# A change to a kernel

A Trainium2 kernel in Tile. Each change is traced through the code before it is run; then its result is given, and at the end why.

## The inputs

From the reference program:

~~~python
D_MODEL = 1024
BATCH = 1
SEQ = 1024
DEPTH = 2
CHUNK = 64
N_A = DEPTH // 2
N_B = DEPTH - N_A
GMLP_BLOCK = 128
GATE_DIM = 2 * D_MODEL
A_GROUPS = 8
A_GROUP_DIM = GATE_DIM // A_GROUPS
B_HEADS = 8
QK_NOPE = 128
QK_ROPE = 64
V_HEAD = 128
Q_LORA = 384
KV_LORA = 256
ROPE_THETA = 10000.0
Q_BLOCK = 128
D_FF = 4 * D_MODEL
EPS = 1e-6
kernel_name = "yoco_gmlp_mla_sqrelu_trunk"
_drawn_inputs = setup_inputs
def setup_inputs(seed: int = 0) -> dict:
    key = jax.random.key(seed)
    ks = jax.random.split(key, 24)
    def nrm(k, shape, fan_in, mult=1.0):
        return jax.random.normal(k, shape, jnp.float32) * (mult * fan_in ** -0.5)
    def gain(k, shape):
        return 1.0 + 0.05 * jax.random.normal(k, shape, jnp.float32)
    x = jax.random.normal(ks[0], (BATCH, SEQ, D_MODEL), jnp.float32)
    offset = jax.random.randint(ks[1], (BATCH, 1), 0, 4096, dtype=jnp.int32)
    positions = offset + jnp.arange(SEQ, dtype=jnp.int32)[None, :]
    return {
        "x": x,
        "positions": positions,
        "norm_mix_g": gain(ks[2], (DEPTH, D_MODEL)),
        "norm_mlp_g": gain(ks[3], (DEPTH, D_MODEL)),
        "a_w_in": nrm(ks[4], (N_A, D_MODEL, 2 * GATE_DIM), D_MODEL),
        "a_ln_v_g": gain(ks[5], (N_A, GATE_DIM)),
        "a_ln_v_b": 0.02 * jax.random.normal(ks[6], (N_A, GATE_DIM), jnp.float32),
        "a_w_s": nrm(ks[7], (N_A, A_GROUPS, GMLP_BLOCK, GMLP_BLOCK), GMLP_BLOCK, 0.5),
        "a_b_s": 1.0 + 0.1 * jax.random.normal(ks[8], (N_A, A_GROUPS, GMLP_BLOCK), jnp.float32),
        "a_w_out": nrm(ks[9], (N_A, GATE_DIM, D_MODEL), GATE_DIM),
        "b_w_q_a": nrm(ks[10], (N_B, D_MODEL, Q_LORA), D_MODEL),
        "b_q_norm_g": gain(ks[11], (N_B, Q_LORA)),
        "b_w_q_b": nrm(ks[12], (N_B, Q_LORA, B_HEADS * (QK_NOPE + QK_ROPE)), Q_LORA),
        "b_w_o": nrm(ks[13], (N_B, B_HEADS * V_HEAD, D_MODEL), B_HEADS * V_HEAD),
        "kv_src_norm_g": gain(ks[14], (D_MODEL,)),
        "kv_w_a": nrm(ks[15], (D_MODEL, KV_LORA + QK_ROPE), D_MODEL),
        "kv_a_norm_g": gain(ks[16], (KV_LORA,)),
        "kv_w_b": nrm(ks[17], (KV_LORA, B_HEADS * (QK_NOPE + V_HEAD)), KV_LORA),
        "mlp_w1": nrm(ks[18], (DEPTH, D_MODEL, D_FF), D_MODEL),
        "mlp_w2": nrm(ks[19], (DEPTH, D_FF, D_MODEL), D_FF, 0.5),
        "final_norm_g": gain(ks[20], (D_MODEL,)),
    }
def setup_inputs(seed=0):
    import zlib
    import numpy as np
    out = dict(_drawn_inputs(seed))
    spreads = {}
    factors = {'a_ln_v_g': 4.544,
     'a_ln_v_b': 8.0,
     'b_q_norm_g': 8.0,
     'kv_src_norm_g': 5.178,
     'kv_a_norm_g': 5.189}
    for name, (base, spread) in spreads.items():
        noise = np.random.default_rng([zlib.crc32(name.encode()), seed]).standard_normal(out[name].shape)
        drawn = base * np.exp(spread * noise) if base else spread * noise
        out[name] = __import__('jax').numpy.asarray(drawn.astype(out[name].dtype))
    for name, factor in factors.items():
        out[name] = (out[name] * factor).astype(out[name].dtype)
    return out
~~~

## The kernel

This version passes the check below. Parts that the changes do not touch are left out, as marked.

~~~python
import math
from contextlib import ExitStack
import concourse.bass as bass
import concourse.tile as tile
from concourse import mybir
from concourse.masks import make_identity
from concourse._compat import with_exitstack
F32 = mybir.dt.float32
F32R = mybir.dt.float32r
I32 = mybir.dt.int32
BF16 = mybir.dt.bfloat16
AF = mybir.ActivationFunctionType
# ... lines 13 to 16 left out
P = 128
S = 1024
D = 1024
NT = S // P
NK = D // P
GATE = 2 * D
GROUPS = 8
BLK = 128
H = 8
DN = 128
DR = 64
DV = 128
QL = 384
KVL = 256
DFF = 4 * D
EPS = 1e-6
THETA = 10000.0
CHUNK = 64
NEG = -3.0e38
N_SLOT = 31
N_W = 6
# ... lines 38 to 44 stand in the diff
    pi = Fraction(314159265358979323846264338327950288419716939937510, 10 ** 50)
    rest = 1 / (2 * pi)
    out = []
    for _ in range(n):
# ... lines 49 to 55 left out
def trunk_kernel(ctx: ExitStack, tc: tile.TileContext, ins, out):
    nc = tc.nc
    cpool = ctx.enter_context(tc.tile_pool(name="cpool", bufs=1))
    act = ctx.enter_context(tc.tile_pool(name="act", bufs=N_SLOT))
    wp = ctx.enter_context(tc.tile_pool(name="wp", bufs=N_W))
    wrp = ctx.enter_context(tc.tile_pool(name="wrp", bufs=N_WR))
    stp = ctx.enter_context(tc.tile_pool(name="stp", bufs=N_ST))
# ... lines 63 to 66 left out
    def nm(s):
        uid[0] += 1
        return f"{s}{uid[0]}"
    def slot(shape, dt, name):
        return act.tile(shape, dt, tag="s", name=nm(name))
    def wslot(shape, dt, name):
        return wp.tile(shape, dt, tag="w", name=nm(name))
    def t2(shape, name, dt=F32):
        return t2p.tile(shape, dt, tag="t2", name=nm(name))
    def ps(name):
        return psp.tile([P, 512], F32, tag="ps", name=nm(name))
    def flat(ap):
        return ap.rearrange("p a b -> p (a b)")
    tmp = t2([P, 2, P], "tmp0")
    make_identity(nc, tmp[:, 0])
    identr = cpool.tile([P, P], F32R, name="identr")
    nc.vector.tensor_copy(identr, tmp[:, 0])
    nc.vector.memset(tmp[:, 1], 1.0)
    onesr = cpool.tile([P, P], F32R, name="onesr")
# ... lines 86 to 97 stand in the diff
        ("lng", ins["a_ln_v_g"][0], 16), ("lnb", ins["a_ln_v_b"][0], 16),
        ("final", ins["final_norm_g"], 8), ("src", ins["kv_src_norm_g"], 8),
# ... lines 100 to 116 stand in the diff
    def rsqrt(dst, src, mult, n):
        xx = cpool.tile([P, 8], F32, tag="rs_x", bufs=2, name=nm("rsx"))[:, :n]
        ii = cpool.tile([P, 8], I32, tag="rs_i", bufs=2, name=nm("rsi"))[:, :n]
        aa = cpool.tile([P, 8], F32, tag="rs_a", bufs=2, name=nm("rsa"))[:, :n]
        yy = cpool.tile([P, 8], F32, tag="rs_y", bufs=2, name=nm("rsy"))[:, :n]
# ... lines 122 to 131 stand in the diff
            nc.tensor.matmul(p[:, t:t + 1], lhsT=ssq[:, (4 * j + t) * P:(4 * j + t + 1) * P], rhs=ones[:, 0:1],
                             start=True, stop=True)
        return p[:, 0:4]
    def bcast_rows(dst, col, j):
        pp = ps("bcp")
        for t in range(4):
            dg = cpool.tile([P, P], F32, tag="dg", bufs=2, name=nm("dg"))
            nc.vector.tensor_scalar(dg, ident, col[:, 4 * j + t:4 * j + t + 1], None, op0=ALU.mult)
            nc.tensor.matmul(pp[:, t * P:(t + 1) * P], lhsT=ones, rhs=dg, start=True, stop=True)
        nc.vector.tensor_copy(dst[:, j * 512:(j + 1) * 512], pp)
    def split(hi, lo, src):
        nc.scalar.copy(hi, src)
        nc.vector.tensor_tensor(lo, src, hi.bitcast(F32), op=ALU.subtract)
    def split_gain(hi, lo, src, g):
        nc.scalar.mul(hi, src, g)
        nc.vector.scalar_tensor_tensor(lo, src, g, hi.bitcast(F32), op0=ALU.mult, op1=ALU.subtract)
    PASSES = ((0, 0), (0, 1), (1, 0))
    def quarter(raw):
        q = []
        for p in range(4):
            x = slot([P, 2, 512], F32R, "xq")
# ... lines 153 to 161 stand in the diff
        return w
    def prod(o, w, xq, first):
        for p in range(4):
            for ip, (wi, xi) in enumerate(PASSES):
                nc.tensor.matmul(o, lhsT=w[:, wi, p, :], rhs=xq[p][:, xi, :],
                                 start=first and p == 0 and ip == 0, stop=p == 3 and ip == 2,
                                 skip_group_check=True)
    def load_rows(src, k_par, csl, pool=None):
        shape = [P, 4, csl.stop - csl.start]
        r = slot(shape, F32, "wr") if pool == "s" else wrp.tile(shape, F32, tag="wr", name=nm("wr"))
        nc.sync.dma_start(r, src[k_par][:, :, csl])
# ... lines 173 to 192 stand in the diff
        A11, A21, A12, A22 = R[0][:, :, lo], R[0][:, :, hi], R[1][:, :, lo], R[1][:, :, hi]
        w1 = w_piece(A11)
        S1 = stp.tile([P, 4, P], F32, tag="st", name=nm("S1"))
        nc.gpsimd.tensor_tensor(S1, A21, A22, op=ALU.add)
        S2 = stp.tile([P, 4, P], F32, tag="st", name=nm("S2"))
        nc.gpsimd.tensor_tensor(S2, S1, A11, op=ALU.subtract)
        nc.gpsimd.tensor_tensor(A21, A11, A21, op=ALU.subtract)
# ... lines 200 to 206 left out
        nc.gpsimd.tensor_tensor(S2, A12, S2, op=ALU.subtract)
# ... lines 208 to 224 left out
    h_d = [scratch(1, f"h_d{i}")[0] for i in range(4)]
    y_d = [scratch(4, f"y_d{i}") for i in range(2)]
    g_d = scratch(2, "g_d")
    o_d = scratch(1, "o_d")
    NF = DR // 2
    cosT = cpool.tile([P, NT, NF], F32, name="cosT")
    sinT = cpool.tile([P, NT, NF], F32, name="sinT")
    def rope_tables():
# ... lines 233 to 243 left out
        it = t2([P, 2, NT * NF], "rope_i", I32)
        rr = t2([P, NT * NF], "rope_r", F32R)
        ang, lo, acc, f = (fr[:, i] for i in range(4))
# ... lines 247 to 252 left out
        hi = rr.bitcast(F32)
        nc.vector.tensor_tensor(lo, ang, hi, op=ALU.subtract)
# ... lines 255 to 269 left out
        nc.vector.tensor_scalar(f, acc, 0.25, None, op0=ALU.add)
        wrap(f)
        nc.scalar.activation(flat(sinT), acc, AF.Sin, scale=2.0 * math.pi)
        nc.scalar.activation(flat(cosT), f, AF.Sin, scale=2.0 * math.pi)
    def rope(dst, src, t0, nt, nh):
        c = cosT[:, t0:t0 + nt, :].unsqueeze(2).broadcast_to([P, nt, nh, NF])
        s = sinT[:, t0:t0 + nt, :].unsqueeze(2).broadcast_to([P, nt, nh, NF])
        x1, x2 = src[:, :, :, 0:NF], src[:, :, :, NF:DR]
        for (p1, p2, op, d) in ((x1, x2, ALU.subtract, dst[:, :, :, 0:NF]), (x2, x1, ALU.add, dst[:, :, :, NF:DR])):
            tt = t2([P, 2, nt, nh, NF], "rt")
            nc.vector.tensor_tensor(tt[:, 0], p1, c, op=ALU.mult)
            nc.vector.tensor_tensor(tt[:, 1], p2, s, op=ALU.mult)
            nc.vector.tensor_tensor(d, tt[:, 0], tt[:, 1], op=op)
    ssx = cpool.tile([P, NT], F32, name="ssx")
# ... lines 284 to 321 stand in the diff
            for t in range(4):
                oo = o[t // 2][:, (t % 2) * 256:(t % 2 + 1) * 256]
                for p in range(4):
                    for ip, (wi, xi) in enumerate(((0, 0), (1, 0), (0, 1))):
# ... lines 326 to 330 left out
        def v_out(V, m, j, psum=None):
            for t in range(4):
                src = V[:, t, :] if psum is None else psum[t // 2][:, (t % 2) * 256:(t % 2 + 1) * 256]
# ... lines 334 to 346 left out
        S1 = wslot([P, 4, 256], F32, "vS1")
        nc.gpsimd.tensor_tensor(S1, R[1, 0], R[1, 1], op=ALU.add)
# ... lines 349 to 353 left out
        nc.gpsimd.tensor_tensor(S1, S1, R[0, 0], op=ALU.subtract)
# ... lines 355 to 358 left out
        nc.gpsimd.tensor_tensor(R[0, 0], R[0, 0], R[1, 0], op=ALU.subtract)
# ... lines 360 to 363 left out
        tok_prod(a, R[1, 1], X0[4], False)
        v_out(slot([P, 4, 256], F32, "V"), 1, 0, a)
        nc.gpsimd.tensor_tensor(S1, R[0, 1], S1, op=ALU.subtract)
        tok_prod(c, S1, X0[3], False)
# ... lines 368 to 373 stand in the diff
    rstd = cpool.tile([P, NT], F32, name="rstd")
    rsqrt(rstd, mv[:, :, 1], 1.0, NT)
    def spatial(g):
        wsb = cpool.tile([P, 2, P], F32, tag="wsb", bufs=2, name=nm("wsb"))
# ... lines 378 to 384 left out
        for part in range(2):
            nc.tensor.matmul(wps[:, P:2 * P], lhsT=onesr, rhs=wsT[:, part], start=part == 0, stop=part == 1)
        B2 = cpool.tile([P, 2, P], F32, tag="B2", bufs=2, name=nm("B2"))
        for m in range(2):
            nc.vector.scalar_tensor_tensor(B2[:, m, :], wps[:, P:2 * P], gain("lnb", 2 * g + m), wsb[:, 1],
                                           op0=ALU.mult, op1=ALU.add)
# ... lines 391 to 397 stand in the diff
        V = []
        for j in range(2):
            v = slot([P, 4, 256], F32, "V")
            nc.sync.dma_start(v, v_d[g, j])
# ... lines 402 to 405 left out
        def gate(m, j, u, in_psum):
            sl = slice(j * 512, (j + 1) * 512)
            if in_psum:
                src, u = u, t2([P, 512], "u")
# ... lines 410 to 416 left out
            for t in range(4):
                for ip, (vi, wi) in enumerate(PASSES):
                    nc.tensor.matmul(pv[:, t * P:(t + 1) * P], lhsT=vh[:, vi, t, :], rhs=wsT[:, wi, :],
                                     start=ip == 0, stop=ip == 2)
            sv = t2([P, 4, P], "sv")
# ... lines 422 to 442 stand in the diff
            def loadB(i, j):
                B[i, j] = []
                for pp in range(2):
# ... lines 446 to 513 stand in the diff
        if (i, p) == (0, 0):
            nc.scalar.activation(ssq[:, sl], hn, AF.Square)
        else:
            sq = t2([P, 512], "sq")
            nc.scalar.activation(sq, hn, AF.Square)
            nc.gpsimd.tensor_tensor(ssq[:, sl], ssq[:, sl], sq, op=ALU.add)
    def collector(gname):
        ssq = cpool.tile([P, S], F32, tag="ssq", name=nm("ssq"))
        order = {}
        def after(i, j, p, hn, x):
            if gname is None:
                nc.scalar.copy(x, hn)
            else:
                nc.scalar.mul(x, hn, gain(gname, 2 * p + i))
            first = order.setdefault(j, (i, p))
# ... lines 529 to 642 stand in the diff
                    t = 2 * q + t2_
# ... lines 644 to 662 stand in the diff
        w = [stp.tile(shape, F32R, tag="st", name=nm(name)) for _ in range(2)]
        split(w[0], w[1], r)
        return w
    def project(w, T, name):
        res = []
        for j in range(2):
            o = ps(name + "p")
            for k in range(len(T)):
                for ip, (wi, xi) in enumerate(PASSES):
                    nc.tensor.matmul(o, lhsT=w[wi][:, k, :], rhs=T[k][j][:, xi, :],
                                     start=k == 0 and ip == 0, stop=k == len(T) - 1 and ip == 2)
            x = slot([P, 2, 512], F32R, name)
# ... lines 675 to 684 stand in the diff
            for i in range(2):
                t = 2 * tp + i
                for k in range(2):
                    for ip, (wi, xi) in enumerate(((0, 0), (1, 0), (0, 1))):
                        nc.tensor.matmul(o[:, i * 256:(i + 1) * 256],
                                         lhsT=ckvT[k][t // 4][:, xi, (t % 4) * P:(t % 4 + 1) * P], rhs=flat(wv[k][wi]),
                                         start=k == 0 and ip == 0, stop=k == 1 and ip == 2)
            v = slot([P, 2, 2, 2 * DV], F32R, "vt")
# ... lines 693 to 707 stand in the diff
            ti = slice((i % 4) * P, (i % 4 + 1) * P)
            qp = qh[:, i * P:(i + 1) * P]
            ql = qt[i // 4]
            ops = [(ql[:, 0, ti], kt, 0), (ql[:, 0, ti], kt, 1), (ql[:, 1, ti], kt, 0), (qp, kpe, 0), (qp, kpe, 1)]
# ... lines 712 to 723 left out
            pr = wrp.tile([P, S], F32, tag="wr", name=nm("prob"))
            for c, n in chunks:
                nc.scalar.activation(pr[:, c * 512:c * 512 + n], sc[c][:, 0:n], AF.Exp, bias=mx[:, 2:3], scale=scale,
                                     accum_out=mx[:, 3 + c:4 + c])
            if len(chunks) > 1:
                nc.vector.tensor_tensor(mx[:, 3:4], mx[:, 3:4], mx[:, 4:5], op=ALU.add)
# ... lines 730 to 741 stand in the diff
            blocks = [(0, 0), (0, 1), (1, 0), (1, 1)] if g < jp else [(0, 0), (0, 1), (1, 1)]
            for n, (b, ii) in enumerate(blocks):
                kb = 2 * g + b
                nc.tensor.transpose(pt[:, n * P:(n + 1) * P], prob[ii][:, kb * P:(kb + 1) * P], ident)
            n = len(blocks) * P
# ... lines 747 to 752 stand in the diff
            c0 = 256 * (kb % 2)
            for ip, (vi, pi) in enumerate(PASSES):
                nc.tensor.matmul(po[:, q0:256], lhsT=vt[kb // 2][:, vi, kb % 2, vsl],
                                 rhs=PT[kb // 2][:, pi, c0:c0 + 256 - q0],
# ... lines 757 to 759 left out
        of = ofs[h, jp // 2]
        nc.scalar.copy(of[0][:, (jp % 2) * 256:(jp % 2 + 1) * 256], po[:, :256])
        of[1] += 1
# ... lines 763 to 790 stand in the diff
    count = [0, 0]
    def after4(i, j, p, hn, x):
        nc.scalar.mul(x, hn, gain("final", 2 * p + i))
        pt = ps("fin")
# ... lines 795 to 801 left out
        if count[j] == NK:
            rj = rf4[:, 4 * j:4 * j + 4]
# ... lines 804 to 832 left out
~~~

## The check

Each version is built for the chip and then run in the instruction-level simulator with its race detector on. The run must end, and the outputs must be finite and agree with the reference within bounds. A version can fail by a data race, a semaphore race, a deadlock, NaN or inf, wrong values, a read of memory that it has not written, or a refusal by the build. The simulator fills memory that was never written with NaN and refuses most reads of bytes that still belong to an earlier tile. Tile gives a tile its slot at its first write; tiles of one tag take their slots in the order in which the code first writes them, while other ready work may be reordered; a deadlock over slots is found when the kernel is built. The race detector takes semaphore waits and drains, with what follows from them, as order. Queue order serves between TensorE's matmuls and transposes, except in the row-tile case below; on another engine it does not order a compute instruction's write after an earlier compute instruction's read, whatever the distance. It also counts as data races, when nothing orders them, two engines on one PSUM bank and 32-partition quadrant, reads included; two matmuls from different row tiles of one tiling mode into one bank and quadrant; and two Pool instructions in which different Q7 cores both read or both write the same 16 partitions, the cores being counted from each operand's start partition. A wait on an engine's compute instruction covers its earlier compute instructions. Most reads of SBUF or PSUM bytes last written under another tensor's name are refused, padding included.

## Change 1, to the kernel above

~~~diff
--- before.py
+++ after.py
@@ -38,7 +38,6 @@
 N_WR = 4
 N_ST = 4
 N_T2 = 7
-JP_ORDER = (0, 1, 2, 3)
 def _inv_2pi_pieces(n):
     import numpy as np
     from fractions import Fraction
@@ -86,12 +85,6 @@
     nc.vector.tensor_copy(onesr, tmp[:, 1])
     ident = identr.bitcast(F32)
     ones = onesr.bitcast(F32)
-    xin = ins["x"].rearrange("o (t p) d -> (o t) p d", p=P)
-    xt = []
-    for t in range(4):
-        xx = slot([P, D], F32, "x")
-        nc.sync.dma_start(xx, xin[t])
-        xt.append(xx)
     rows = [
         ("mix0", ins["norm_mix_g"][0], 8), ("mix1", ins["norm_mix_g"][1], 8),
         ("mlp0", ins["norm_mlp_g"][0], 8), ("mlp1", ins["norm_mlp_g"][1], 8),
@@ -100,17 +93,28 @@
         ("qn", ins["b_q_norm_g"][0], 3), ("kvn", ins["kv_a_norm_g"], 2),
     ]
     nrow = sum(n for _, _, n in rows)
-    grow = t2([nrow, P], "grow")
+    gT = cpool.tile([P, nrow], F32, name="gT")
     gcol = {}
     r0 = 0
     for name, ap, n in rows:
-        nc.scalar.dma_start(grow[r0:r0 + n, :], ap.rearrange("(r p) -> r p", p=P))
         gcol[name] = r0
         r0 += n
-    gT = cpool.tile([P, nrow], F32, name="gT")
-    gps = ps("gps")
-    nc.tensor.transpose(gps[:, :nrow], grow, ident[:nrow, :nrow])
-    nc.vector.tensor_copy(gT, gps[:, :nrow])
+    def load_gains(part):
+        grow = t2([nrow, P], "grow")
+        n0 = n1 = gcol[part[0][0]]
+        for name, ap, n in part:
+            nc.scalar.dma_start(grow[n1 - n0:n1 - n0 + n, :], ap.rearrange("(r p) -> r p", p=P))
+            n1 += n
+        gps = ps("gps")
+        nc.tensor.transpose(gps[:, :n1 - n0], grow[:n1 - n0], ident[:n1 - n0, :n1 - n0])
+        nc.vector.tensor_copy(gT[:, n0:n1], gps[:, :n1 - n0])
+    xin = ins["x"].rearrange("o (t p) d -> (o t) p d", p=P)
+    xt = []
+    for t in range(4):
+        xx = slot([P, D], F32, "x")
+        nc.sync.dma_start(xx, xin[t])
+        xt.append(xx)
+    load_gains(rows[:1])
     def gain(name, k):
         c = gcol[name] + k
         return gT[:, c:c + 1]
@@ -122,10 +126,10 @@
         nc.vector.tensor_scalar(xx, src, mult, EPS, op0=ALU.mult, op1=ALU.add)
         nc.vector.tensor_scalar(ii, xx.bitcast(I32), 1, None, op0=ALU.logical_shift_right)
         nc.vector.tensor_scalar(yy.bitcast(I32), ii, -1.0, float(0x5F3759DF), op0=ALU.mult, op1=ALU.add)
-        for it in range(4):
+        for it in range(3):
             nc.vector.scalar_tensor_tensor(aa, yy, -0.5, xx, op0=ALU.mult, op1=ALU.mult)
             nc.vector.tensor_tensor(aa, aa, yy, op=ALU.mult)
-            nc.vector.scalar_tensor_tensor(dst if it == 3 else yy, aa, 1.5, yy, op0=ALU.add, op1=ALU.mult)
+            nc.vector.scalar_tensor_tensor(dst if it == 2 else yy, aa, 1.5, yy, op0=ALU.add, op1=ALU.mult)
     def tok_sums(ssq, j, name):
         p = ps(name)
         for t in range(4):
@@ -153,9 +157,9 @@
             split(x[:, 0], x[:, 1], raw[p // 2][:, p % 2])
             q.append(x)
         return q
-    def tsum(dst, a, b, op):
-        for x, y, z in zip(dst, a, b):
-            nc.vector.tensor_tensor(flat(x), flat(y), flat(z), op=op)
+    def tsum(dst, a, b, op, engines=None):
+        for x, y, z, e in zip(dst, a, b, engines or (nc.vector, nc.vector)):
+            e.tensor_tensor(flat(x), flat(y), flat(z), op=op)
     def w_piece(src):
         w = wslot([P, 2, 4, P], F32R, "w")
         split(w[:, 0], w[:, 1], src)
@@ -173,20 +177,32 @@
         return r
     def by_parity(w):
         return w.rearrange("(p i q) c -> i q p c", i=2, q=P)
-    def resident(raw, flip):
-        B = {(a, b): raw[(a ^ flip, b ^ flip)] for a in range(2) for b in range(2)}
-        X = {1: quarter(B[0, 0])}
-        tsum(B[0, 0], B[0, 1], B[0, 0], ALU.subtract)
-        X[5] = quarter(B[0, 0])
-        tsum(B[0, 0], B[1, 1], B[0, 0], ALU.subtract)
-        X[6] = quarter(B[0, 0])
-        X[3] = quarter(B[1, 1])
-        tsum(B[0, 1], B[1, 1], B[0, 1], ALU.subtract)
-        X[7] = quarter(B[0, 1])
-        X[2] = quarter(B[1, 0])
-        tsum(B[0, 0], B[1, 0], B[0, 0], ALU.subtract)
-        X[4] = quarter(B[0, 0])
-        return X
+    TENG = (nc.vector, nc.gpsimd)
+    class Resident:
+        def __init__(self, raw, flip):
+            self.raw, self.flip = raw, flip
+            self.B, self.X = None, {}
+        def __getitem__(self, n):
+            f, raw = self.flip, self.raw
+            if n not in self.X:
+                if n in (1, 2, 3):
+                    self.X[n] = quarter(raw[{1: (f, f), 2: (1 - f, f), 3: (1 - f, 1 - f)}[n]])
+                    return self.X[n]
+                if self.B is None:
+                    self.B = {(a, b): raw[(a ^ f, b ^ f)] for a in range(2) for b in range(2)}
+                B = self.B
+                if n == 5:
+                    T1 = [slot([P, 2, 512], F32, "T1") for _ in range(2)]
+                    tsum(T1, B[0, 1], B[0, 0], ALU.subtract, TENG)
+                    B[0, 0] = T1
+                elif n == 6:
+                    tsum(B[0, 0], B[1, 1], B[0, 0], ALU.subtract, TENG)
+                elif n == 7:
+                    tsum(B[0, 1], B[1, 1], B[0, 1], ALU.subtract, TENG)
+                elif n == 4:
+                    tsum(B[0, 0], B[1, 0], B[0, 0], ALU.subtract, TENG)
+                self.X[n] = quarter(B[0, 1] if n == 7 else B[0, 0])
+            return self.X[n]
     def pair_block(X, R, finish):
         lo, hi = slice(0, P), slice(P, 2 * P)
         a, c = ps("a"), ps("c")
@@ -284,38 +300,56 @@
     rx = cpool.tile([P, NT], F32, name="rx")
     rbc = cpool.tile([P, S], F32, tag="rbc", name="rbc_u")
     raw0 = {}
-    for j in range(2):
-        if j == 1:
-            xt = []
-            for t in range(4, NT):
-                xx = slot([P, D], F32, "x")
-                nc.sync.dma_start(xx, xin[t])
-                xt.append(xx)
+    def x_half(j, xt):
         for i in range(2):
             raw0[i, j] = [slot([P, 2, 512], F32, "xr") for _ in range(2)]
             for pp in range(2):
-                hr = slot([P, 2, 512], F32, "hr")
                 for p2 in range(2):
                     k = 2 * (2 * pp + p2) + i
                     pt = ps("xtp")
                     for t in range(4):
                         nc.tensor.transpose(pt[:, t * P:(t + 1) * P], xt[t][:, k * P:(k + 1) * P], ident)
-                    nc.scalar.mul(raw0[i, j][pp][:, p2], pt, gain("mix0", k))
-                    nc.vector.tensor_copy(hr[:, p2], pt)
-                nc.scalar.dma_start(h_d[0][i, j, pp], hr)
+                    if p2 == 0:
+                        nc.scalar.copy(raw0[i, j][pp][:, p2], pt)
+                    else:
+                        nc.vector.tensor_copy(raw0[i, j][pp][:, p2], pt)
+    def x_keep(j):
+        for i in range(2):
+            for pp in range(2):
+                nc.sync.dma_start(h_d[0][i, j, pp], raw0[i, j][pp])
+    def x_norm(j, xt):
         for t in range(4):
             junk = t2([P, D], "junk", BF16)
             nc.scalar.activation(junk, xt[t], AF.Square, accum_out=ssx[:, 4 * j + t:4 * j + t + 1])
         rsqrt(rx[:, 4 * j:4 * j + 4], ssx[:, 4 * j:4 * j + 4], 1.0 / D, 4)
-        bcast_rows(rbc, rx, j)
-    X0 = resident(raw0, 0)
     w_in = by_parity(ins["a_w_in"][0])
+    def in_rows(a, csl):
+        r = load_rows(w_in, a, csl)
+        g = gT[:, gcol["mix0"] + a:gcol["mix0"] + 8:2].unsqueeze(2).broadcast_to([P, 4, 256])
+        nc.gpsimd.tensor_tensor(r, r, g, op=ALU.mult)
+        return r
+    def v_rows(g2, m, a):
+        c0 = GATE + g2 * 512 + m * 256
+        return in_rows(a, slice(c0, c0 + 256))
+    R_v = {(m, a): v_rows(0, m, a) for a, m in ((0, 0), (1, 0))}
+    xt2 = []
+    for t in range(4, NT):
+        xx = slot([P, D], F32, "x")
+        nc.sync.dma_start(xx, xin[t])
+        xt2.append(xx)
+    R_v.update({(m, a): v_rows(0, m, a) for a, m in ((0, 1), (1, 1))})
+    x_half(0, xt)
+    X0 = Resident(raw0, 0)
+    X0[1], X0[2]
+    x_keep(0)
+    x_half(1, xt2)
+    x_keep(1)
+    x_norm(0, xt)
+    x_norm(1, xt2)
     v_d = dpool.tile([GROUPS, 2, P, 4, 256], F32, name="v_d")
     stats = cpool.tile([P, NT, GROUPS, 6], F32, name="stats")
     for g2 in range(GROUPS // 2):
-        c0 = GATE + g2 * 512
-        R = {(m, a): load_rows(w_in, a, slice(c0 + m * 256, c0 + (m + 1) * 256))
-             for a, m in ((0, 0), (1, 0), (0, 1), (1, 1))}
+        R = R_v if g2 == 0 else {(m, a): v_rows(g2, m, a) for a, m in ((0, 0), (1, 0), (0, 1), (1, 1))}
         def tok_prod(o, src, xq, first):
             w = [wslot([P, 4, 256], F32R, "wv") for _ in range(2)]
             split(w[0], w[1], src)
@@ -368,6 +402,10 @@
         for q in range(2):
             nc.vector.tensor_tensor(V12[:, 2 * q:2 * q + 2], bank(c[q]), V12[:, 2 * q:2 * q + 2], op=ALU.add)
         v_out(V12, 0, 1)
+        if g2 == 0:
+            load_gains(rows[1:])
+    for j in range(2):
+        bcast_rows(rbc, rx, j)
     mv = cpool.tile([P, NT, 2], F32, name="mv")
     for t in range(NT):
         nc.vector.bn_aggr(mv[:, t, :], stats[:, t].rearrange("p g s -> p (g s)"))
@@ -391,7 +429,7 @@
         return wsT, B2
     spat = [spatial(0)]
     for g in range(GROUPS):
-        R = [load_rows(w_in, a, slice(g * 256, (g + 1) * 256)) for a in range(2)]
+        R = [in_rows(a, slice(g * 256, (g + 1) * 256)) for a in range(2)]
         wsT, B2 = spat.pop(0)
         if g + 1 < GROUPS:
             spat.append(spatial(g + 1))
@@ -422,21 +460,18 @@
             nc.vector.scalar_tensor_tensor(
                 sv, pv.rearrange("p (a b) -> p a b", b=P), gain("lng", 2 * g + m),
                 B2[:, m, :].unsqueeze(1).broadcast_to([P, 4, P]), op0=ALU.mult, op1=ALU.add)
-            nc.gpsimd.tensor_tensor(u, u, flat(sv), op=ALU.mult)
+            nc.vector.tensor_tensor(u, u, flat(sv), op=ALU.mult)
             nc.scalar.dma_start(g_d[g // 4, m, j, g % 4 // 2][:, g % 2], u)
         pair_block(X0, R, gate)
-    def down(y, nch, wsrc, hprev, hnext, scale_bc, after):
+    def down(y, nch, wsrc, hprev, hnext, after, order=(1, 2, 5, 6, 7, 4, 3)):
         acc = {(i, j): [slot([P, 2, 512], F32, "acc") for _ in range(2)] for i in range(2) for j in range(2)}
-        def fin(i, j, p):
-            x = acc[i, j][p // 2][:, p % 2]
-            if scale_bc is not None:
-                nc.vector.tensor_tensor(x, x, scale_bc[:, j * 512:(j + 1) * 512], op=ALU.mult)
-            hn = t2([P, 512], "hn")
-            nc.sync.dma_start(hn, hprev[i, j, p // 2][:, p % 2])
-            nc.vector.tensor_tensor(hn, hn, x, op=ALU.add)
-            if hnext is not None:
-                nc.scalar.dma_start(hnext[i, j, p // 2][:, p % 2], hn)
-            after(i, j, p, hn, x)
+        waiting = []
+        def load_acc(i, j):
+            for pp in range(2):
+                nc.sync.dma_start(acc[i, j][pp], hprev[i, j, pp])
+        def flush():
+            while waiting:
+                after(*waiting.pop(0))
         for ch in range(nch):
             wk = by_parity(wsrc[ch * 1024:(ch + 1) * 1024])
             B, R = {}, []
@@ -446,68 +481,74 @@
                     r = slot([P, 2, 512], F32, "yr")
                     nc.sync.dma_start(r, y[ch, i, j, pp])
                     B[i, j].append(r)
+            def loadR(m):
+                R.append([load_rows(wk, a, slice(m * 256, (m + 1) * 256), "s" if m >= 2 else None) for a in range(2)])
             loadB(0, 0)
-            R.append([load_rows(wk, a, slice(0, 256)) for a in range(2)])
-            loadB(1, 0)
-            for m in range(1, 4):
-                R.append([load_rows(wk, a, slice(m * 256, (m + 1) * 256), "s" if m >= 2 else None) for a in range(2)])
-            loadB(0, 1)
+            loadR(0)
+            if ch == 0:
+                load_acc(0, 0)
+            loadR(1)
+            loadB(*((1, 0) if order[1] == 2 else (0, 1)))
+            loadR(2)
+            loadR(3)
+            if ch == 0:
+                load_acc(1, 1)
+                load_acc(0, 1)
+            loadB(*((0, 1) if order[1] == 2 else (1, 0)))
             loadB(1, 1)
+            if ch == 0:
+                load_acc(1, 0)
             lo, hi = slice(0, P), slice(P, 2 * P)
             a = [ps("da") for _ in range(4)]
             def put(i, j, m, src, last):
                 x = acc[i, j][m // 2][:, m % 2]
-                if ch == 0 and (i, j, m) not in seen:
-                    nc.scalar.copy(x, src)
-                    seen.add((i, j, m))
+                flush()
+                if last and ch == nch - 1:
+                    hn = t2([P, 512], "hn")
+                    nc.vector.tensor_tensor(hn, src, x, op=ALU.add)
+                    if hnext is not None:
+                        nc.scalar.dma_start(hnext[i, j, m // 2][:, m % 2], hn)
+                    waiting.append((i, j, m, hn, x))
                 else:
                     nc.vector.tensor_tensor(x, src, x, op=ALU.add)
-                if last and ch == nch - 1:
-                    fin(i, j, m)
-            if ch == 0:
-                seen = set()
-            xq = quarter(B[0, 0])
-            for m in range(4):
-                prod(a[m], w_piece(R[m][0][:, :, lo]), xq, True)
-                put(0, 0, m, a[m], False)
-            xq = quarter(B[1, 0])
-            for m in range(4):
-                b = ps("db")
-                prod(b, w_piece(R[m][1][:, :, lo]), xq, True)
-                put(0, 0, m, b, True)
-            tsum(B[0, 0], B[0, 1], B[0, 0], ALU.subtract)
-            xq = quarter(B[0, 0])
-            for m in range(4):
-                A11, A21, A12, A22 = R[m][0][:, :, lo], R[m][0][:, :, hi], R[m][1][:, :, lo], R[m][1][:, :, hi]
-                S1 = stp.tile([P, 4, P], F32, tag="st", name=nm("S1"))
-                nc.gpsimd.tensor_tensor(S1, A21, A22, op=ALU.add)
-                nc.gpsimd.tensor_tensor(A21, A11, A21, op=ALU.subtract)
-                nc.gpsimd.tensor_tensor(A11, S1, A11, op=ALU.subtract)
-                nc.gpsimd.tensor_tensor(A12, A12, A11, op=ALU.subtract)
-                c = ps("dc")
-                prod(c, w_piece(S1), xq, True)
-                put(1, 1, m, c, False)
-                put(0, 1, m, c, False)
-            tsum(B[0, 0], B[1, 1], B[0, 0], ALU.subtract)
-            xq = quarter(B[0, 0])
-            for m in range(4):
-                prod(a[m], w_piece(R[m][0][:, :, lo]), xq, False)
-                put(0, 1, m, a[m], False)
-            tsum(B[0, 1], B[1, 1], B[0, 1], ALU.subtract)
-            xq = quarter(B[0, 1])
-            for m in range(4):
-                prod(a[m], w_piece(R[m][0][:, :, hi]), xq, False)
-                put(1, 1, m, a[m], True)
-            tsum(B[1, 0], B[1, 0], B[0, 0], ALU.subtract)
-            xq = quarter(B[1, 0])
-            for m in range(4):
-                prod(a[m], w_piece(R[m][1][:, :, hi]), xq, False)
-                put(1, 0, m, a[m], True)
-            xq = quarter(B[1, 1])
-            for m in range(4):
-                c = ps("dc")
-                prod(c, w_piece(R[m][1][:, :, lo]), xq, True)
-                put(0, 1, m, c, True)
+            for n in order:
+                if n == 5:
+                    tsum(B[0, 0], B[0, 1], B[0, 0], ALU.subtract)
+                elif n == 6:
+                    tsum(B[0, 0], B[1, 1], B[0, 0], ALU.subtract)
+                elif n == 7:
+                    tsum(B[0, 1], B[1, 1], B[0, 1], ALU.subtract)
+                elif n == 4:
+                    tsum(B[1, 0], B[1, 0], B[0, 0], ALU.subtract)
+                xq = quarter(B[{2: (1, 0), 7: (0, 1), 4: (1, 0), 3: (1, 1)}.get(n, (0, 0))])
+                for m in range(4):
+                    A11, A21, A12, A22 = R[m][0][:, :, lo], R[m][0][:, :, hi], R[m][1][:, :, lo], R[m][1][:, :, hi]
+                    if n == 5:
+                        S1 = stp.tile([P, 4, P], F32, tag="st", name=nm("S1"))
+                        nc.gpsimd.tensor_tensor(S1, A21, A22, op=ALU.add)
+                        nc.gpsimd.tensor_tensor(A21, A11, A21, op=ALU.subtract)
+                        nc.gpsimd.tensor_tensor(A11, S1, A11, op=ALU.subtract)
+                    elif n == 3:
+                        nc.gpsimd.tensor_tensor(A12, A12, A11, op=ALU.subtract)
+                    w = w_piece({1: A11, 2: A12, 6: A11, 7: A21, 4: A22, 3: A12}.get(n) if n != 5 else S1)
+                    o = a[m] if n in (1, 6, 7, 4) else ps("dc")
+                    prod(o, w, xq, n not in (6, 7, 4))
+                    if n == 1:
+                        put(0, 0, m, o, False)
+                    elif n == 2:
+                        put(0, 0, m, o, True)
+                    elif n == 5:
+                        put(1, 1, m, o, False)
+                        put(0, 1, m, o, False)
+                    elif n == 6:
+                        put(0, 1, m, o, False)
+                    elif n == 7:
+                        put(1, 1, m, o, True)
+                    elif n == 4:
+                        put(1, 0, m, o, True)
+                    else:
+                        put(0, 1, m, o, True)
+        flush()
         return acc
     def squares(ssq, i, j, p, hn):
         sl = slice(j * 512, (j + 1) * 512)
@@ -529,114 +570,132 @@
             squares(ssq, *((0, j, 0) if first == (i, p) else (1, j, 1)), hn)
         return ssq, after
     ssq1, after1 = collector("mlp0")
-    raw1 = down(g_d, 2, ins["a_w_out"][0], h_d[0], h_d[1], None, after1)
+    raw1 = down(g_d, 2, ins["a_w_out"][0], h_d[0], h_d[1], after1)
     def mlp(l, raw, ssq, hprev, hnext, after):
         w1 = by_parity(ins["mlp_w1"][l])
-        X = resident(raw, 1)
-        rb = None
+        X = Resident(raw, 1)
+        r2 = cpool.tile([P, NT], F32, tag="r2", bufs=1, name=nm("r2"))
+        rb = cpool.tile([P, S], F32, tag="rbc", name=nm("rbc"))
         for f in range(DFF // 256):
             R = [load_rows(w1, a ^ 1, slice(f * 256, (f + 1) * 256)) for a in range(2)]
             def relu2(m, b, z, in_psum):
                 j = b ^ 1
-                if in_psum:
-                    src, z = z, t2([P, 512], "y")
-                    nc.scalar.activation(z, src, AF.Relu)
-                    nc.scalar.activation(z, z, AF.Square)
-                else:
-                    nc.vector.scalar_tensor_tensor(z, z, 0.0, z, op0=ALU.max, op1=ALU.mult)
-                nc.scalar.dma_start(y_d[l][f // 4, m, j, f % 4 // 2][:, f % 2], z)
+                rj = rb[:, j * 512:(j + 1) * 512]
+                if f == 0 and (m, b) == (0, 1):
+                    for q in range(2):
+                        rq = r2[:, 4 * q:4 * q + 4]
+                        nc.vector.tensor_scalar(rq, tok_sums(ssq, q, "tsum"), 1.0 / D, EPS, op0=ALU.mult, op1=ALU.add)
+                        nc.vector.reciprocal(rq, rq)
+                        bcast_rows(rb, r2, q)
+                y = t2([P, 512], "y")
+                nc.vector.tensor_tensor(y, z, rj, op=ALU.mult)
+                nc.vector.scalar_tensor_tensor(y, z, 0.0, y, op0=ALU.max, op1=ALU.mult)
+                nc.scalar.dma_start(y_d[l][f // 4, m, j, f % 4 // 2][:, f % 2], y)
             pair_block(X, R, relu2)
-            if f == 0:
-                r2 = cpool.tile([P, NT], F32, tag="r2", bufs=1, name=nm("r2"))
-                rb = cpool.tile([P, S], F32, tag="rbc", name=nm("rbc"))
-                for j in range(2):
-                    rj = r2[:, 4 * j:4 * j + 4]
-                    nc.vector.tensor_scalar(rj, tok_sums(ssq, j, "tsum"), 1.0 / D, EPS, op0=ALU.mult, op1=ALU.add)
-                    nc.vector.reciprocal(rj, rj)
-                    bcast_rows(rb, r2, j)
-        return down(y_d[l], 4, ins["mlp_w2"][l], hprev, hnext, rb, after)
+        return down(y_d[l], 4, ins["mlp_w2"][l], hprev, hnext, after)
+    rope_tables()
     ssq2, after2 = collector(None)
     raw2 = mlp(0, raw1, ssq1, h_d[1], h_d[2], after2)
-    rope_tables()
     rh = cpool.tile([P, NT], F32, name="rh")
     X2 = {}
-    for j in range(2):
-        rsqrt(rh[:, 4 * j:4 * j + 4], tok_sums(ssq2, j, "sums2"), 1.0 / D, 4)
-        for i in range(2):
-            X2[i, j] = quarter(raw2[i, j])
-    def latent(wsrc, gname, cols, nlat, tag):
-        wt = []
-        for k in range(NK):
-            r = t2([P, cols], tag + "wr")
-            nc.sync.dma_start(r, wsrc[k * P:(k + 1) * P, :])
-            w = slot([P, 2, cols], F32R, tag + "w")
-            split_gain(w[:, 0], w[:, 1], r, gain(gname, k))
-            wt.append(w)
-        raw = [slot([P, 2, cols], F32, tag + "raw") for _ in range(NT // 2)]
-        ss = cpool.tile([P, NT], F32, name=tag + "ss")
-        rl = cpool.tile([P, NT], F32, name=tag + "rl")
-        for t in range(NT):
-            j, tt = t // 4, t % 4
-            o = ps("lps")[:, :cols]
+    class Latent:
+        def __init__(self, wsrc, gname, cols, nlat, gn, tag, place):
+            self.cols, self.nlat, self.gn, self.tag = cols, nlat, gn, tag
+            self.wt = []
             for k in range(NK):
-                for ip, (wi, xi) in enumerate(((0, 0), (1, 0), (0, 1))):
-                    nc.tensor.matmul(o, lhsT=X2[k % 2, j][k // 2][:, xi, tt * P:(tt + 1) * P], rhs=wt[k][:, wi, :],
-                                     start=k == 0 and ip == 0, stop=k == NK - 1 and ip == 2)
-            rr = raw[t // 2][:, t % 2, :]
-            nc.scalar.mul(rr, o, rh[:, t:t + 1])
-            junk = t2([P, QL], "junk")
-            nc.scalar.activation(junk[:, :nlat], rr[:, :nlat], AF.Square, accum_out=ss[:, t:t + 1])
-            if tt == 3:
-                rsqrt(rl[:, 4 * j:4 * j + 4], ss[:, 4 * j:4 * j + 4], 1.0 / nlat, 4)
-        return raw, rl
-    def latent_T(raw, rl, nlat, gn, tag):
-        T = [[None, None] for _ in range(nlat // P)]
-        for j in range(2):
+                r = t2([P, cols], tag + "wr")
+                nc.sync.dma_start(r, wsrc[k * P:(k + 1) * P, :])
+                w = {"wr": lambda: wrp.tile([P, 2, cols], F32R, tag="wr", name=nm("wl")),
+                     "w": lambda: wslot([P, 2, cols], F32R, "wl"),
+                     "s": lambda: slot([P, 2, cols], F32R, "wl")}[place[k]]()
+                split_gain(w[:, 0], w[:, 1], r, gain(gname, k))
+                self.wt.append(w)
+            self.ss = cpool.tile([P, NT], F32, name=tag + "ss")
+            self.rl = cpool.tile([P, NT], F32, name=tag + "rl")
+            self.raw = {}
+            self.T = [[None, None] for _ in range(nlat // P)]
+        def rows(self, j):
+            cols, nlat = self.cols, self.nlat
+            for tt in range(4):
+                t = 4 * j + tt
+                if tt % 2 == 0:
+                    self.raw[t // 2] = slot([P, 2, cols], F32, self.tag + "raw")
+                o = ps("lps")[:, :cols]
+                for k in range(NK):
+                    for ip, (wi, xi) in enumerate(((0, 0), (1, 0), (0, 1))):
+                        nc.tensor.matmul(o, lhsT=X2[k % 2, j][k // 2][:, xi, tt * P:(tt + 1) * P],
+                                         rhs=self.wt[k][:, wi, :],
+                                         start=k == 0 and ip == 0, stop=k == NK - 1 and ip == 2)
+                rr = self.raw[t // 2][:, t % 2, :]
+                nc.scalar.mul(rr, o, rh[:, t:t + 1])
+                junk = t2([P, QL], "junk")
+                nc.scalar.activation(junk[:, :nlat], rr[:, :nlat], AF.Square, accum_out=self.ss[:, t:t + 1])
+        def finish(self, j):
+            nlat = self.nlat
+            rsqrt(self.rl[:, 4 * j:4 * j + 4], self.ss[:, 4 * j:4 * j + 4], 1.0 / nlat, 4)
             for t in range(4 * j, 4 * j + 4):
-                rr = raw[t // 2][:, t % 2, :nlat]
-                nc.vector.tensor_scalar(rr, rr, rl[:, t:t + 1], None, op0=ALU.mult)
+                rr = self.raw[t // 2][:, t % 2, :nlat]
+                nc.vector.tensor_scalar(rr, rr, self.rl[:, t:t + 1], None, op0=ALU.mult)
             for k in range(nlat // P):
                 pt = ps("ltp")
                 for t in range(4):
                     tb = 4 * j + t
-                    nc.tensor.transpose(pt[:, t * P:(t + 1) * P], raw[tb // 2][:, tb % 2, k * P:(k + 1) * P], ident)
-                T[k][j] = slot([P, 2, 512], F32R, tag + "T")
-                split_gain(T[k][j][:, 0], T[k][j][:, 1], pt, gain(gn, k))
-        return T
-    kvraw, kvrl = latent(ins["kv_w_a"], "src", KVL + DR, KVL, "kv")
-    qraw, qrl = latent(ins["b_w_q_a"][0], "mix1", QL, QL, "q")
-    ckvT = latent_T(kvraw, kvrl, KVL, "kvn", "kv")
+                    nc.tensor.transpose(pt[:, t * P:(t + 1) * P], self.raw[tb // 2][:, tb % 2, k * P:(k + 1) * P], ident)
+                self.T[k][j] = x = slot([P, 2, 512], F32R, self.tag + "T")
+                split_gain(x[:, 0], x[:, 1], pt, gain(self.gn, k))
     kpe = []
-    for j in range(2):
+    def rope_key(raw, j):
         kr = t2([P, 4, 1, DR], "kr")
         for q in range(2):
-            rope(kr[:, 2 * q:2 * q + 2], kvraw[2 * j + q][:, :, KVL:KVL + DR].unsqueeze(2), 4 * j + 2 * q, 2, 1)
+            rope(kr[:, 2 * q:2 * q + 2], raw[2 * j + q][:, :, KVL:KVL + DR].unsqueeze(2), 4 * j + 2 * q, 2, 1)
         kh = t2([P, 4, 2, DR], "kh", F32R)
         kl = t2([P, 4, 2, DR], "kl", F32R)
         for d in range(2):
             nc.vector.tensor_copy(kh[:, :, d, :], kr[:, :, 0, :])
             nc.vector.tensor_tensor(kl[:, :, d, :], kr[:, :, 0, :], kh[:, :, d, :].bitcast(F32), op=ALU.subtract)
+        return kh, kl
+    def rope_key_T(kx):
         kp = slot([P, 2, 512], F32R, "kpe")
-        for part, kx in ((0, kh), (1, kl)):
+        for part in range(2):
             pt = ps("kpt")
             for i in range(4):
-                nc.tensor.transpose(pt[:, i * P:(i + 1) * P].bitcast(F32R), flat(kx[:, i]), identr)
+                nc.tensor.transpose(pt[:, i * P:(i + 1) * P].bitcast(F32R), flat(kx[part][:, i]), identr)
             nc.vector.tensor_copy(kp[:, part], pt)
         kpe.append(kp)
-    cqT = latent_T(qraw, qrl, QL, "qn", "q")
+    kv = Latent(ins["kv_w_a"], "src", KVL + DR, KVL, "kvn", "kv", ["wr"] * 4 + ["w"] * 4)
+    for i in range(2):
+        X2[i, 0] = quarter(raw2[i, 0])
+    rsqrt(rh[:, 0:4], tok_sums(ssq2, 0, "sums2"), 1.0 / D, 4)
+    kv.rows(0)
+    lq = Latent(ins["b_w_q_a"][0], "mix1", QL, QL, "qn", "q", ["w"] * 2 + ["s"] * 6)
+    for i in range(2):
+        X2[i, 1] = quarter(raw2[i, 1])
+    lq.rows(0)
+    rsqrt(rh[:, 4:8], tok_sums(ssq2, 1, "sums2"), 1.0 / D, 4)
+    kv.rows(1)
+    kx = rope_key(kv.raw, 0)
+    kv.finish(0)
+    rope_key_T(kx)
+    lq.rows(1)
+    kx = rope_key(kv.raw, 1)
+    kv.finish(1)
+    rope_key_T(kx)
+    lq.finish(0)
+    ckvT, cqT = kv.T, lq.T
     wqb = ins["b_w_q_b"][0].rearrange("(k p) (h c) -> p k h c", p=P, c=DN + DR)
     wkvb = ins["kv_w_b"].rearrange("(k p) (h c) -> p k h c", p=P, c=DN + DV)
-    def rope_queries(hh):
-        w = []
-        for k in range(3):
-            r = t2([P, 4, DR], "wqr")
-            nc.sync.dma_start(r, wqb[:, k, 4 * hh:4 * hh + 4, DN:DN + DR])
-            ww = t2([P, 2, 4 * DR], "wqp", F32R)
-            split(ww[:, 0], ww[:, 1], flat(r))
-            w.append(ww)
-        qpe = [slot([P, S], F32R, "qpe") for _ in range(4)]
-        for j in range(2):
-            qq = []
+    class RopeQueries:
+        def __init__(self, hh):
+            self.w = []
+            for k in range(3):
+                r = t2([P, 4, DR], "wqr")
+                nc.sync.dma_start(r, wqb[:, k, 4 * hh:4 * hh + 4, DN:DN + DR])
+                ww = stp.tile([P, 2, 4 * DR], F32R, tag="st", name=nm("wqp"))
+                split(ww[:, 0], ww[:, 1], flat(r))
+                self.w.append(ww)
+            self.out = [slot([P, S], F32R, "qpe") for _ in range(4)]
+        def rotate(self, j):
+            self.qq = []
             for q in range(2):
                 o = ps("qpps")
                 for t2_ in range(2):
@@ -644,19 +703,19 @@
                     for k in range(3):
                         for ip, (wi, xi) in enumerate(((0, 0), (1, 0), (0, 1))):
                             nc.tensor.matmul(o[:, t2_ * 256:(t2_ + 1) * 256], lhsT=cqT[k][j][:, xi, t * P:(t + 1) * P],
-                                             rhs=w[k][:, wi, :], start=k == 0 and ip == 0, stop=k == 2 and ip == 2)
+                                             rhs=self.w[k][:, wi, :], start=k == 0 and ip == 0, stop=k == 2 and ip == 2)
                 rot = t2([P, 2, 4, DR], "rot")
                 rope(rot, o.rearrange("p (a b c) -> p a b c", a=2, b=4), 4 * j + 2 * q, 2, 4)
                 qx = slot([P, 2, 4, 2, DR], F32R, "qx")
                 for t2_ in range(2):
                     split(qx[:, t2_, :, 0, :], qx[:, t2_, :, 1, :], rot[:, t2_])
-                qq.append(qx)
+                self.qq.append(qx)
+        def turn(self, j):
             for h in range(4):
                 pt = ps("qpt")
                 for t in range(4):
-                    nc.tensor.transpose(pt[:, t * P:(t + 1) * P].bitcast(F32R), flat(qq[t // 2][:, t % 2, h]), identr)
-                nc.vector.tensor_copy(qpe[h][:, j * 512:(j + 1) * 512], pt)
-        return qpe
+                    nc.tensor.transpose(pt[:, t * P:(t + 1) * P].bitcast(F32R), flat(self.qq[t // 2][:, t % 2, h]), identr)
+                nc.vector.tensor_copy(self.out[h][:, j * 512:(j + 1) * 512], pt)
     def small_w(src, shape, name):
         r = t2(shape, name + "r")
         nc.sync.dma_start(r, src)
@@ -675,10 +734,9 @@
             split(x[:, 0], x[:, 1], o)
             res.append(x)
         return res
-    def values(hp):
-        wv = []
-        for k in range(2):
-            wv.append(small_w(wkvb[:, k, 2 * hp:2 * hp + 2, DN:DN + DV], [P, 2, DV], "wv"))
+    def values_w(hp):
+        return [small_w(wkvb[:, k, 2 * hp:2 * hp + 2, DN:DN + DV], [P, 2, DV], "wv") for k in range(2)]
+    def values(wv):
         vt = []
         for tp in range(NT // 2):
             o = ps("vvps")
@@ -693,15 +751,14 @@
             split(v[:, 0], v[:, 1], o.rearrange("p (a b) -> p a b", b=256))
             vt.append(v)
         return vt
-    def keys(h):
-        return project(small_w(wkvb[:, :, h, 0:DN], [P, 2, DN], "wk"), ckvT, "kt")
-    def queries(h):
-        return project(small_w(wqb[:, :, h, 0:DN], [P, 3, DN], "wq"), cqT, "qt")
+    def keys_w(h):
+        return small_w(wkvb[:, :, h, 0:DN], [P, 2, DN], "wk")
+    def queries_w(h):
+        return small_w(wqb[:, :, h, 0:DN], [P, 3, DN], "wq")
     scale = float(DN + DR) ** -0.5
-    def scores(h, jp):
+    def scores(h, jp, prob, half):
         kt, qt, qh = kts[h], qts[h], qpe[h]
-        prob = []
-        for i in (2 * jp, 2 * jp + 1):
+        for i in (2 * jp + half,):
             nk = (i + 1) * P
             chunks = [(c, min(512, nk - c * 512)) for c in range((nk + 511) // 512)]
             sc = [ps("sc") for _ in chunks]
@@ -730,12 +787,8 @@
             nc.vector.reciprocal(mx[:, 5:6], mx[:, 3:4])
             nc.vector.tensor_scalar(pr[:, :nk], pr[:, :nk], mx[:, 5:6], None, op0=ALU.mult)
             prob.append(pr)
-        return prob
     ofs = {}
-    def mix(h, jp, prob):
-        vt = vts[h // 2]
-        nkb = 2 * jp + 2
-        vsl = slice((h % 2) * DV, (h % 2 + 1) * DV)
+    def turn(jp, prob):
         PT = []
         for g in range(jp + 1):
             pt = ps("ptp")
@@ -747,6 +800,11 @@
             x = wslot([P, 2, 512], F32R, "PT")
             split(x[:, 0, :n], x[:, 1, :n], pt[:, :n])
             PT.append(x)
+        return PT
+    def mix(h, jp, PT):
+        vt = vts[h // 2]
+        nkb = 2 * jp + 2
+        vsl = slice((h % 2) * DV, (h % 2 + 1) * DV)
         po = ps("po")
         for kb in range(nkb):
             q0 = P if kb == nkb - 1 else 0
@@ -763,28 +821,57 @@
         if of[1] == 2:
             nc.scalar.dma_start(o_d[0, h % 2, jp // 2, h // 4][:, h // 2 % 2], of[0])
     kts, qts, vts, qpe = {}, {}, {}, []
-    vts[0] = values(0)
-    kts[0] = keys(0)
-    qpe += rope_queries(0)
-    qts[0] = queries(0)
-    steps = [(h, jp) for h in range(H) for jp in JP_ORDER]
-    prob = {steps[0]: scores(*steps[0])}
+    vts[0] = values(values_w(0))
+    kts[0] = project(keys_w(0), ckvT, "kt")
+    lq.finish(1)
+    rq = RopeQueries(0)
+    qpe += rq.out
+    rq.rotate(0)
+    kts[1] = project(keys_w(1), ckvT, "kt")
+    rq.turn(0)
+    rq.rotate(1)
+    qts[0] = project(queries_w(0), cqT, "qt")
+    rq.turn(1)
+    steps = [(h, jp) for h in range(H) for jp in range(NT // 2)]
+    prob = {st: [] for st in steps}
+    scores(*steps[0], prob[steps[0]], 0)
+    scores(*steps[0], prob[steps[0]], 1)
+    w = {}
     for n, (h, jp) in enumerate(steps):
         at = n % 4
-        if n + 1 < len(steps):
-            prob[steps[n + 1]] = scores(*steps[n + 1])
-        mix(h, jp, prob.pop((h, jp)))
+        nxt = steps[n + 1] if n + 1 < len(steps) else None
+        if nxt:
+            scores(*nxt, prob[nxt], 0)
+        PT = turn(jp, prob.pop((h, jp)))
+        if nxt:
+            scores(*nxt, prob[nxt], 1)
+        mix(h, jp, PT)
         if h + 1 < H:
             if at == 0:
-                kts[h + 1] = keys(h + 1)
-                if h == 2:
-                    qpe += rope_queries(1)
-            if at == 1:
-                qts[h + 1] = queries(h + 1)
+                if h > 0:
+                    w["k"] = keys_w(h + 1)
+                w["q"] = queries_w(h + 1)
+            elif at == 1:
+                if h > 0:
+                    kts[h + 1] = project(w["k"], ckvT, "kt")
                 if h % 2 == 1:
-                    vts[h // 2 + 1] = values(h // 2 + 1)
+                    w["v"] = values_w(h // 2 + 1)
+            elif at == 2:
+                qts[h + 1] = project(w["q"], cqT, "qt")
+                if h % 2 == 1:
+                    vts[h // 2 + 1] = values(w["v"])
+        if h == 1 and at == 3:
+            rq = RopeQueries(1)
+            qpe += rq.out
+            rq.rotate(0)
+        elif h == 2 and at == 1:
+            rq.turn(0)
+        elif h == 2 and at == 3:
+            rq.rotate(1)
+        elif h == 3 and at == 0:
+            rq.turn(1)
     ssq3, after3 = collector("mlp1")
-    raw3 = down(o_d, 1, ins["b_w_o"][0], h_d[2], h_d[3], None, after3)
+    raw3 = down(o_d, 1, ins["b_w_o"][0], h_d[2], h_d[3], after3, (1, 5, 2, 6, 7, 4, 3))
     ot = {}
     ssq4 = cpool.tile([P, S], F32, tag="ssq", name="ssq4")
     rf4 = cpool.tile([P, NT], F32, name="rf4")
~~~

### Trace

1. Hunks in order.
- `JP_ORDER` goes; `steps` uses `range(NT // 2)`.
- Gains load in two parts, `rows[:1]` early and `rows[1:]` after g2=0; `gT`, tags "t2", "ps".
- `rsqrt` runs 3 Newton steps.
- `tsum` takes engines; lazy `Resident` with a new `T1` pair in tag "s", half on GpSimd.
- x front: `raw0` unscaled and stored to `h_d[0]`; "mix0" multiplies the weight rows on GpSimd; `xt2` loaded early; `bcast_rows(rbc...)` after the v loop.
- Gate multiply moves to VectorE.
- `down`: `acc` preloaded from `hprev`, deferred `after`, product `order`.
- `mlp`: the 1/rms² factor moves into `relu2`; `rope_tables()` earlier.
- `Latent`, `RopeQueries` classes; weights in "wr", "w", "s", "st".
- Attention: scores by half, `turn` split from `mix`, new schedule.

2. Gains. "mix0" is columns 0..7, written before `in_rows`. For a=1 the slice `1:8:2` gives columns 1,3,5,7; `by_parity` row is p·256+i·128+q, so k=2p+i, matching. The rest are read from `spatial(0)` onwards, after `load_gains(rows[1:])`. That call moves 8+8+8+16+16+8+8+3+2=77 rows, reads `grow[:77]` only, and `mv` follows. The GpSimd multiply has `r` and `g` in SBUF, both from partition 0. Closed.

3. `rsqrt`. The initial error is about 3.4e-2; e→1.5e² gives 1.8e-3, 4.6e-6, 3e-11. Three steps reach fp32.

4. Tag "s" at the front, 31 slots. `xt` 4, `xt2` 4, `raw0[*,0]` 4 =12. X[1], X[2] add 8; `xt` stays live until `x_norm(0)`. `raw0[*,1]` 4 gives 24. `x_norm` frees 8, `raw0[1,0]` frees 2 after `x_keep(0)`: 14 (X1, X2, three raw pairs). Five quarters remain, each adding 4. In the order 5,6,7,4,3: `T1` +2, `raw0[0,0]` −2, X5 18, X6 22, X7 26−2=24, and so on towards 28 plus V tiles.

5. Is `Resident` right for every request order? With n=4: `tsum(B[0, 0], B[1, 0], B[0, 0])` reads `raw[(1^f, f)]` and needs T2 in `B[0,0]`, so 5 and 6 must come first. Step 4 is corrected: `B[1,0]` is held in `self.B` and read at n=4, so those 2 slots stay; the base is 16. The printed v-loop uses `R[1,1]` with `X0[4]` after the S1, S2, S3 updates (products 5, 6, 7), then `X0[3]`. Counts: X5 20, X6 24, X7 28−2=26, X4 30−2=28, X3 32−2. At X3, tiles p=0,1 read `raw[0]`, whose release frees one slot: 28+2=30, −1, +2=31, −1=30, of which `T1` was wrongly kept.

6. Recount. `T1` dies once X4 is quartered. Before X4: X1,2,5,6,7 =20, `T1` 2, `B[1,0]` 2, `B[1,1]` 2 =26. The `tsum` frees `B[1,0]`: 24. X4 adds 4 and frees `T1`: 26. X3 adds 4 and frees `B[1,1]`: 28, peak 29. Now V tiles held across these points. U2=P1+P6 sits in bank `a`; V12 must be copied before P7 is added, so V12 is live from product 6 until `v_out(V12, 0, 1)` after X3. V11 and V22 are output and freed. During X3: 26+V12=27, p0 28, p1 29, −1, p2 29, p3 30. One slot is left, and the tile of `v_out(slot([P, 4, 256], F32, "V"), 1, 0, a)`, first written before X3, holds it until its store ends. The lines allocating V11, V12 and V22 are left out.

7. Values of X. X[1] is quartered before n=5, and n=5 writes to fresh `T1`, leaving `raw0[0,0]` intact for `x_keep(0)`. n=7 overwrites `raw0[0,1]` after `x_keep(1)` reads it; Tile tracks that write after read. In `mlp`, `self.B` is built at the first of 5..7, when all four raw pairs exist. `X0[1], X0[2]` touch only `raw[(0,0)]`, `raw[(1,0)]`, written by `x_half(0)`.

8. Tag "wr", 4 slots. `R_v` takes all four before the v loop; their readers need only X0, which needs no "wr" slot. `x_keep` on the sync queue is written after those loads and, for its data, waits on PSUM copies only. No cycle.

9. `down`. `acc` 8, B 8, R[2], R[3] 4, `xq` 4, next quarter up to 4: 28, as before except `acc` is written earlier. At entry from `pair_block`, X tiles (28) free as the last block finishes, which needs no slot from `down`. `load_acc` writes all of `acc` before any `put`. Sums: (0,0)=h+P1+P2; (1,1)=h+P5+(P1+P6+P7); (0,1)=h+P5+(P1+P6)+P3; (1,0)=h+P1+P6+P7+P4 with B[1,0]−T2 carrying the sign. The A12 update moved to n=3 uses A11=S2, unchanged since n=5, so order (1,5,2,...) reads original A12 at n=2; `B[1,0]` is untouched until n=4. `after` overwrites `x` after `hn` read it; `waiting` holds one `hn` at a time, and the last `flush()` empties it. Banks: four `a` plus "dc", plus `pt` in `after4`; within 8.

10. `relu2`. max(z,0)·(z·r2)=relu(z)²·r2, a per-token factor, so it commutes with w2. `rb` must be written before its first read: is (m,b)=(0,1) the first `finish` call? The finish order of `pair_block` is left out. With `X[2]`, `X[1]` available, (0,0) would be a natural first finish; banks `a`, `c` are allocated first, and P1 stays in `a` for later accumulation. The edited `relu2` always takes a fresh `y`, and each VectorE op has at most one PSUM input. This read stays open on unprinted lines. `rb` shares tag "rbc" with `rbc_u`, dead after the gate loop.

11. Latents. kv weights: 4 "wr", 4 "w"; lq takes the other 2 "w" of 6, and 6 "s". Count "s": `raw2` 8, X2[*,0] +8−4=12, kv raw 14, lq weights 20, X2[*,1] +8−4 =24 (peak near 26), lq raw 26, X2[*,0] freed 18, kv raw 20. Ample. `rh[:,0:4]` is written before `kv.rows(0)`, `rh[:,4:8]` before `kv.rows(1)`. `rope_key` reads columns 256..319, `finish` scales 0..255.

12. Tag "st", 4 slots. `values_w` takes 4, freed by `values`. `RopeQueries(0)` holds 3 until `rotate(1)`, yet `keys_w(1)` needs 2 ("w = [stp.tile(...) for _ in range(2)]") before it. Written order: wqp×3, `rotate(0)`, wk hi takes slot 4, wk lo needs a fifth. wk hi frees only after `project`, which needs wk lo (`PASSES` (1,0)); the wqp tiles free only after `rotate(1)`. Can `rotate(1)` run early? It needs `ps("qpps")`, `rot` in "t2" and `qx` in "s". Tiles of one tag are first written in code order, so its "ps" tiles follow the `ktp` tiles of `project(keys_w(1))`. `ktp` j=0 is first written by pass (0,0) with wk hi only, as is j=1, so both can be written. Next come the four `qpt` of `turn(0)`, each copied out and freed, then `qpps`: possible. In "s", `qx` of `rotate(1)` follows the "kt" tiles, whose first write `split(x[:,0], x[:,1], o)` needs the finished product. The last wqp readers are the matmuls, though: both `qpps` banks can fill without `qx`. `ktp` j=1 does not block either: its `start` matmul is free of j=0, a different tile. So a reordering path exists: 2 `ktp` + `qpt` + 2 `qpps` banks fit in 8.

13. The later loop: from (h=1, at=3) to (h=2, at=3) wqp holds 3 slots, while h=2 at=0 writes `keys_w(3)` and `queries_w(3)`, 4 tiles. wk lo waits for `rotate(1)` at (2, at=3). Its `qpps` follow in "ps" order the tiles of steps at=1, 2, including `ktp` 2 and `qtp` 2. `qtp`'s first matmul reads wq hi, an "st" tile written after wk lo. So wq hi waits on wk lo, wk lo on wqp release, that on `qpps`, `qpps` on `qtp`, `qtp` on wq hi: a closed cycle from printed lines and `N_ST = 4`.

14. Weighing. The "st" cycle of step 13 holds on every schedule and is found at build, ahead of the open `rb` read. A deadlock is expected.

Verdict before the run: it deadlocks (chance of passing: 8 in 100).

### Result

The version deadlocked.

~~~text
DeadlockException: Deadlock detected!
Tile wk1925_12706 (needed by I-12708, InstTensorTensor from kernel.py::148) is waiting for a slot of tag 'st' of pool 'stp' (bufs=4); all of that tag's slots are held by wk1924_12705, wqp1894_12576, wqp1896_12581, wqp1898_12586.
If the tiles on a line above must be live at the same time, raise bufs= for their tag or give some of them another tag.
  line 916, in kernel: with tile.TileContext(nc, schedule_with_timeline_sim=True) as tc:
~~~

## Trying a fix

Step 13 found it: `wk1924` and `wk1925` fit head 3's key weights, and the three `wqp` fit `RopeQueries(1)`, held until `rotate(1)`. Only shorter `wqp` lives break the cycle within four slots, so each `rotate` should load its own; step 12's hold is mended too.

~~~diff
--- before.py
+++ after.py
@@ -687,4 +687,8 @@
     class RopeQueries:
         def __init__(self, hh):
+            self.hh = hh
+            self.out = [slot([P, S], F32R, "qpe") for _ in range(4)]
+        def rotate(self, j):
+            hh = self.hh
             self.w = []
             for k in range(3):
@@ -694,6 +698,4 @@
                 split(ww[:, 0], ww[:, 1], flat(r))
                 self.w.append(ww)
-            self.out = [slot([P, S], F32R, "qpe") for _ in range(4)]
-        def rotate(self, j):
             self.qq = []
             for q in range(2):
~~~

Each `rotate` now writes three "st" tiles whose only readers are its own matmuls, so they free before the next `keys_w` needs its second tile. No pool grows; the same weights are loaded and split twice per head group. The "s" count near head 2 reaches about 30 of 31 and was never scheduled to its end; a left-out tile there, or the first use of `rb`, may still fail. The patch itself looks sound. Chance of passing: 77 in 100.

The patched version passed the check.

The pass confirms that `wqp` held across steps was the fault. The patch cures it, at the cost of loading and splitting each rope weight twice; it was not run on a chip, and step 12's part was not tested alone. "Only shorter `wqp` lives" is false: as the message advises, `wqp` in another tag with room would also leave four slots enough. "whose only readers are its own matmuls" is false: `split` reads the hi half too.

## Why change 1 failed

The deciding rule is the check's: tiles of one tag are first written in code order, so a tile that waits for a slot holds back every later tile of its tag. Before the change the rope weights sat in "t2", and `rope_queries` ran both halves inside one call, so no key or query weights came between their load and their last matmul.

On a chip. The build stops while the instructions are being ordered, so no program exists and nothing reaches a chip.

The trace in hindsight. Step 13 decided it, with the correct cycle at h=2.

Step 12 has a false claim: the four `qpt` "each copied out and freed". Their copies first write the `qpe` tiles, which follow the "kt" tiles in tag "s", and those wait on wk lo. All four stay live: 2 `ktp` + 4 `qpt` + 2 `qpps` = 8 banks, none spare; the "ps" slot count is left out. The message's names suggest that the build passed that point.

Step 4's base of 14 slots and step 5's last count, which keeps `T1`, are false; steps 5 and 6 of the trace correct them.

Steps 6 and 10 rested on left-out lines. The patched version keeps those lines, so the "s" count holds at the build and the `rb` read in the simulator.

To carry over. When a routine is split into phases spread over a loop and its tiles move to a small tag, add the slots it holds across the gap to what every call in between takes from that tag. If the sum exceeds `bufs`, follow each tag's first-write order to see whether the releasing phase can run first.
